# A change to a kernel

A Trainium2 kernel in Tile. Each change is traced through the code before it is run; then its result is given, and at the end why.

## The inputs

From the reference program:

~~~python
D_MODEL = 2048
BATCH = 1
SEQ = 256
DEPTH = 1
A_HEADS = 8
A_EXPAND = 128
A_HEAD_V = 128
A_WIDTH = A_HEADS * A_EXPAND
A_CHUNK = 16
B_GROUPS = ((128, 1), (512, 4), (2048, 16))
B_HEADS_PER_GROUP = 4
B_HEADS = B_HEADS_PER_GROUP * len(B_GROUPS)
B_HEAD_DIM = 64
B_WIDTH = B_HEADS * B_HEAD_DIM
B_OUT = B_HEADS_PER_GROUP * B_HEAD_DIM
C_WIDTH = 768
C_KERNEL = 31
REL_BUCKETS = 32
REL_MAX_DIST = 2048
D_FF = 4 * D_MODEL
N_BRANCH = 3
IN_SPLITS = (A_WIDTH, A_WIDTH, A_HEADS * A_HEAD_V, A_HEADS * A_HEAD_V,
             B_WIDTH, B_WIDTH, B_WIDTH, C_WIDTH, C_WIDTH)
IN_WIDTH = sum(IN_SPLITS)
EPS = 1e-6
MASK_VALUE = -1e30
TINY = 1e-30
CTX_LEN = 256
GRID_W = 64
MIX_WIDTH = D_MODEL
MLSTM_HEAD_DIM = 128
MLSTM_HEADS = (MIX_WIDTH // 2) // MLSTM_HEAD_DIM
MLSTM_WIDTH = MLSTM_HEADS * MLSTM_HEAD_DIM
MLSTM_CHUNK = 128
DIFF_V_DIM = 128
DIFF_QK_DIM = DIFF_V_DIM // 2
DIFF_HEADS = (MIX_WIDTH - MLSTM_WIDTH) // DIFF_V_DIM
DIFF_WIDTH = DIFF_HEADS * DIFF_V_DIM
def setup_inputs(seed=0):
    out = dict(first_inputs(seed))
    for name, value in second_inputs(seed + 1).items():
        if name != "x":
            out[name + "_2"] = value
    return out
def setup_inputs(seed=0):
    import zlib
    import numpy as np
    out = dict(_drawn_inputs(seed))
    spreads = {}
    factors = {'rel_bias': 3.021,
     'mix_norm_pre': 4.448,
     'mix_norm_post': 5.625,
     'b_gate': 8.0,
     'hgrn_norm_w': 7.965,
     'conv_b': 8.0,
     'conv_ln_g': 7.338,
     'conv_ln_b': 43.084,
     'mlp_norm_pre': 5.333,
     'mlp_norm_post': 5.621,
     'g_pre_mix_2': 4.424,
     'g_post_mix_2': 4.104,
     'conv_qk_b_2': 64.0,
     'g_mlstm_2': 6.732,
     'lambda_q1_2': 64.0,
     'lambda_k1_2': 64.0,
     'lambda_q2_2': 8.0,
     'lambda_k2_2': 8.0,
     'g_diff_2': 12.138,
     'g_pre_ffn_2': 3.035,
     'g_post_ffn_2': 4.204,
     'conv_ffn_b_2': 8.0}
    for name, (base, spread) in spreads.items():
        noise = np.random.default_rng([zlib.crc32(name.encode()), seed]).standard_normal(out[name].shape)
        drawn = base * np.exp(spread * noise) if base else spread * noise
        out[name] = __import__('jax').numpy.asarray(drawn.astype(out[name].dtype))
    for name, factor in factors.items():
        out[name] = (out[name] * factor).astype(out[name].dtype)
    return out
~~~

## The kernel

This version passes the check below. Parts that the changes do not touch are left out, as marked.

~~~python
import math
from collections import deque
from contextlib import ExitStack
import numpy as np
import concourse.bacc as _bacc
import concourse.bass as bass
import concourse.tile as tile
from concourse import mybir
from concourse.bass_utils import run_bass_kernel_spmd as _run
from concourse._compat import with_exitstack
F32 = mybir.dt.float32
F32R = mybir.dt.float32r
I32 = mybir.dt.int32
AF = mybir.ActivationFunctionType
ALU = mybir.AluOpType
AX = mybir.AxisListType
PSUM = bass.MemoryType.PSUM
DRAM = bass.MemoryType.DRAM
P = 128
D = 2048
KD = D // P
T = 256
EPS = 1e-6
TINY = 1e-30
NEG = -1e30
FIRST = 10_000_000
N_S, N_X = 57, 12
RATES = (0.4, 0.4, 0.7, 0.2)
A_HEADS, A_W = 8, 1024
B_GROUPS = ((128, 1), (512, 4), (2048, 16))
B_SLOTS, B_HD, B_W = 4, 64, 768
C_W, C_K = 768, 31
REL_BUCKETS, REL_MAX_DIST = 32, 2048
OFF_AQ, OFF_AF, OFF_AI, OFF_AG = 0, 1024, 2048, 3072
OFF_BQ, OFF_BV, OFF_CA, OFF_CG = 4096, 5632, 6400, 7168
D_FF = 8192
M_HEADS, M_HD, M_W = 8, 128, 1024
OFF_MQ, OFF_MK, OFF_MV, OFF_MO, OFF_MG = 0, 1024, 2048, 3072, 4096
OFF_DQ, OFF_DK, OFF_DV = 4128, 5152, 6176
D_HEADS, D_QK, D_V = 8, 64, 128
GRID_W, ROPE_BASE = 64, 10000.0
D_FF_2 = 5632
LAM_INIT = 0.8 - 0.6 * math.exp(0.0)
HG_LEVELS = (1, 2, 4, 8, 16, 32)
def _constants():
    i = np.arange(P)
    ident = np.eye(P, dtype=np.float32)
    anti = np.ascontiguousarray(ident[::-1])
    upper = (i[:, None] <= i[None, :]).astype(np.float32)
    rot = np.zeros((P, P), np.float32)
    for p in range(P):
        if (p % 32) < 16:
            rot[p + 16, p] = -1.0
        else:
            rot[p - 16, p] = 1.0
    cst = np.concatenate([ident, anti, upper, rot], axis=1)
    parts = []
    for m in HG_LEVELS:
        tq = np.array([b * 2 * m + m + e for b in range(64 // m) for e in range(m)])
        same = (i[:, None] // (2 * m)) == (tq[None, :] // (2 * m))
        parts.append((same & ((i[:, None] % (2 * m)) < m)).astype(np.float32))
    hmask = np.concatenate(parts, axis=1)
    row = np.repeat(np.arange(T // GRID_W, dtype=np.float32), GRID_W)
    col = np.tile(np.arange(GRID_W, dtype=np.float32), T // GRID_W)
    nf = D_QK // 4
    inv = (np.float32(ROPE_BASE) ** (-np.arange(nf, dtype=np.float32) / np.float32(nf))).astype(np.float32)
    ang = np.stack([row[:, None] * inv, col[:, None] * inv], axis=1)
    ang = np.stack([ang, ang], axis=2).reshape(T, D_QK).astype(np.float32)
    trig = np.concatenate([np.tile(np.cos(ang).T, (2, 1)), np.tile(np.sin(ang).T, (2, 1))], axis=1)
    d = np.arange(512) - 256
    dist = np.maximum(d, 0)
    exact = REL_BUCKETS // 2
    with np.errstate(divide="ignore"):
        lg = np.log(np.maximum(dist, 1).astype(np.float32) / np.float32(exact)) / np.float32(
            math.log(REL_MAX_DIST / exact)) * np.float32(REL_BUCKETS - exact)
    large = exact + lg.astype(np.int32)
    bucket = np.where(dist < exact, dist, np.clip(large, exact, REL_BUCKETS - 1))
    onehot = np.zeros((REL_BUCKETS + 1, 3, 512), np.float32)
    for g, (window, dil) in enumerate(B_GROUPS):
        ok = (d >= 0) & (d % dil == 0) & (d // dil <= window // dil)
        for e in range(512):
            onehot[bucket[e] if ok[e] else REL_BUCKETS, g, 511 - e] = 1.0
    i, j = i[:, None], i[None, :]
    tri = np.concatenate([i >= j, i > j, i < j], axis=1).astype(np.float32)
    return {"k_cst": cst, "k_trig": trig.astype(np.float32), "k_tri": tri, "k_hmask": hmask,
            "k_onehot": onehot.reshape(REL_BUCKETS + 1, 3 * 512)}
class _Net:
    def __init__(self, ctx, tc, I):
        self.tc, self.nc, self.I = tc, tc.nc, I
        pool = lambda name, **kw: ctx.enter_context(tc.tile_pool(name=name, bufs=1, **kw))
        self.const = pool("const")
        self.wp = pool("wp")
        self.dp = pool("dp")
        self.ps = pool("ps", space=PSUM)
        self.dr = pool("dr", space=DRAM)
        self.n = 0
        self.marks = []
        self.bg = deque()
        self.rate, self.count = 0.0, 0.0
    def nm(self, s):
        self.n += 1
        return f"{s}{self.n}"
    def mark(self, label):
        self.marks.append((self.n, label))
    def load(self, dst, src):
        self.tc.keep_in_program_order(self.nc.sync.dma_start(dst, src))
    def keep(self, shape, name, dt=F32):
        return self.const.tile(shape, dt, tag=name, name=name)
    def S(self, name, shape=(P, 2, T), dt=F32):
        return self.dp.tile(list(shape), dt, tag="S", bufs=N_S, name=self.nm(name))
    def S_list(self, name, n, shape=(P, 2, T), dt=F32):
        return [self.S(name, shape, dt) for _ in range(n)]
    def X(self, name, shape=(P, 2, T), dt=F32):
        return self.dp.tile(list(shape), dt, tag="X", bufs=N_X, name=self.nm(name))
    def small(self, name, shape, bufs=12):
        return self.dp.tile(list(shape), F32, tag="sm", bufs=bufs, name=self.nm(name))
    def mp(self, name, shape=(P, 512), dt=F32):
        return self.ps.tile(list(shape), dt, tag="mp", bufs=4, name=self.nm(name))
    def acc(self, name, shape=(P, 2, T)):
        return self.ps.tile(list(shape), F32, tag="acc", bufs=4, name=self.nm(name))
    def split(self, hi, lo, x):
        self.nc.scalar.activation(hi, x, AF.Copy)
        self.nc.vector.tensor_tensor(lo, x, hi, op=ALU.subtract)
    def tick(self):
        self.count += self.rate
        while self.bg and self.count >= 1.0:
            self.count -= 1.0
            self.bg.popleft()[1]()
        if not self.bg:
            self.count = 0.0
    def need(self, label):
        while any(l == label for l, _ in self.bg):
            self.bg.popleft()[1]()
    def weights(self, w, r0, c0, ncol, nk=2):
        tc, nc = self.tc, self.nc
        with tc.high_priority(offset=FIRST):
            raw = self.wp.tile([P, nk, ncol], F32, tag="raw", bufs=5, name=self.nm("raw"))
            wh = self.wp.tile([P, nk, ncol], F32R, tag="wh", bufs=3, name=self.nm("wh"))
            wl = self.wp.tile([P, nk, ncol], F32R, tag="wl", bufs=3, name=self.nm("wl"))
            nc.sync.dma_start(raw, w[r0:r0 + nk * P, c0:c0 + ncol].rearrange("(k p) n -> p k n", p=P))
            self.split(wh, wl, raw)
        self.tick()
        return wh, wl
    @staticmethod
    def at(x, k):
        return x[k // 2][:, k % 2, :] if isinstance(x, (list, tuple)) else x[:, k, :]
    def col_product(self, w, r0, c0, ncol, acts, evac, nk=KD):
        self.col_products([(w, r0, c0, ncol, evac)], acts, range(nk // 2))
    def col_products(self, jobs, acts, order=range(KD // 2)):
        nc = self.nc
        banks = {}
        order = list(order)
        for u in order:
            for j, (w, r0, c0, ncol, evac) in enumerate(jobs):
                nm = ncol // P
                wh, wl = self.weights(w, r0 + u * 2 * P, c0, ncol)
                for a, (xh, xl) in enumerate(acts):
                    for b in range((nm + 1) // 2):
                        if u == order[0]:
                            banks[j, a, b] = self.acc("ca")
                        ms = range(2 * b, min(2 * b + 2, nm))
                        for kk in range(2):
                            k = 2 * u + kk
                            for m in ms:
                                po = banks[j, a, b][:, m % 2, :]
                                cs = slice(m * P, m * P + P)
                                first = u == order[0] and kk == 0 and m == ms[0]
                                last = u == order[-1] and kk == 1 and m == ms[-1]
                                nc.tensor.matmul(po, wh[:, kk, cs], self.at(xh, k), start=first, stop=False)
                                nc.tensor.matmul(po, wh[:, kk, cs], self.at(xl, k), start=False, stop=False)
                                nc.tensor.matmul(po, wl[:, kk, cs], self.at(xh, k), start=False, stop=last)
        for (j, a, b), ps in banks.items():
            with self.tc.high_priority(offset=FIRST // 2):
                jobs[j][4](a, b, ps)
    def row_product(self, w, r0, c0, ncol, acts, evac, order=range(KD // 2)):
        nc = self.nc
        order = list(order)
        banks = [[self.acc("ra", (P, ncol)) for _ in range(2)] for _ in acts]
        for u in order:
            wh, wl = self.weights(w, r0 + u * 2 * P, c0, ncol)
            for a, (xh, xl) in enumerate(acts):
                for t in range(2):
                    ts = slice(t * P, t * P + P)
                    for kk in range(2):
                        k = 2 * u + kk
                        po = banks[a][t]
                        first, last = u == order[0] and kk == 0, u == order[-1] and kk == 1
                        h, l = self.at(xh, k)[:, ts], self.at(xl, k)[:, ts]
                        nc.tensor.matmul(po, h, wh[:, kk, :], start=first, stop=False)
                        nc.tensor.matmul(po, h, wl[:, kk, :], start=False, stop=False)
                        nc.tensor.matmul(po, l, wh[:, kk, :], start=False, stop=last)
        for a in range(len(acts)):
            for t in range(2):
                with self.tc.high_priority(offset=FIRST // 2):
                    evac(a, t, banks[a][t])
    def setup(self):
        nc, I = self.nc, self.I
        cst = self.keep([P, 4 * P], "cst")
        nc.sync.dma_start(cst, I["k_cst"])
        self.ident, self.anti, self.upper, self.rot = (cst[:, i * P:(i + 1) * P] for i in range(4))
        self.ones = self.keep([P, P], "ones")
        nc.vector.memset(self.ones, 1.0)
        self.eps = self.keep([P, 1], "eps")
        nc.vector.memset(self.eps, EPS)
# ... lines 205 to 213 left out
        ps = self.mp("pk", (P, P))
# ... lines 215 to 222 left out
    def rows(v):
        return v.rearrange("o (r c) -> (o r) c", c=P)
    def ada_block(self, w, c0, cs, finish, now):
        nc = self.nc
        accs = []
        def unit(u):
            def go():
                if u == 0:
                    for _ in cs:
                        accs.append(self.wp.tile([P, 512], F32, tag="aa", bufs=2, name=self.nm("aa")))
# ... lines 233 to 237 left out
                else:
                    tl = self.wp.tile([P, 2, 512], F32, tag="ar", bufs=2, name=self.nm("ar"))
# ... lines 240 to 252 left out
    def queue(self, label, units, now=False):
        for u in units:
            if now:
                u()
            else:
                self.bg.append((label, u))
# ... lines 259 to 276 left out
    def ada_rows(self, label, w, part, bias, post, c):
# ... lines 278 to 291 left out
        return out
    def spread(self, cols, n, name):
        nc = self.nc
        ps = self.mp(name, (P, n * P))
        for j in range(n):
            dg = self.X("dg", (P, P))
            nc.vector.tensor_scalar(dg, self.ident, cols[:, j:j + 1], None, op0=ALU.mult)
            nc.tensor.matmul(ps[:, j * P:(j + 1) * P], self.ones, dg, start=True, stop=True)
        return ps
# ... lines 301 to 303 left out
        ps = self.mp("ss", (P, n))
# ... lines 305 to 308 left out
        nc.scalar.activation(sd, ps, AF.Sqrt, bias=self.eps, scale=1.0 / count)
# ... lines 310 to 312 left out
    def rstd_rows(self, ss, count):
        nc = self.nc
        r = self.small("rr", (P, 1))
        nc.vector.tensor_reduce(r, ss, axis=AX.X, op=ALU.add)
        nc.scalar.activation(r, r, AF.Sqrt, bias=self.eps, scale=1.0 / count)
        nc.vector.reciprocal(r, r)
        return r
    def load_rows(self, src):
        x = [[self.S("x", (P, 512)) for _ in range(4)] for _ in range(2)]
        for t in range(2):
            for n in range(4):
                self.load(x[t][n], src[t * P:(t + 1) * P, n * 512:(n + 1) * 512])
        return x
    def store_rows(self, dst, x):
        for t in range(2):
            for n in range(4):
                self.nc.sync.dma_start(dst[t * P:(t + 1) * P, n * 512:(n + 1) * 512], x[t][n])
    def squares(self, x):
        ss = [self.small("ss", (P, 4)) for _ in range(2)]
        for t in range(2):
            for n in range(4):
                self.square_sum(x[t][n], ss[t][:, n:n + 1])
        return ss
    def square_sum(self, x, out):
        junk = self.X("sq", (P, 512))
        self.nc.scalar.activation(junk, x, AF.Square, accum_out=out)
# ... lines 339 to 374 left out
    def project(self, w, act, order, gw):
        nc = self.nc
        y = [[None] * 4 for _ in range(2)]
        ss = [self.small("ys", (P, 4)) for _ in range(2)]
        for n in range(4):
            def evac(a, t, ps):
                self.square_sum(ps, ss[t][:, n:n + 1])
                y[t][n] = self.S("y", (P, 512))
                nc.vector.tensor_tensor(y[t][n], ps, gw[n], op=ALU.mult)
            self.row_product(w, 0, n * 512, 512, [act], evac, order)
        return y, ss
    def down(self, w, g, G, u, y, ss, gw):
        nc = self.nc
        for n in range(4):
# ... lines 389 to 397 left out
            self.row_product(w, g * 1024, n * 512, 512, [u], evac, range(len(u[0])))
    def conv_columns(self, act):
        nc = self.nc
        w = self.I["w_in"][0]
        sg, u = [None] * 3, [None] * 3
        def gate(b0):
            def evac(a, b, ps):
                sg[b0 + b] = self.S("sg")
                nc.scalar.activation(sg[b0 + b], ps, AF.Sigmoid)
            return evac
        def glu(b0):
            def evac(a, b, ps):
                u[b0 + b] = self.S("u")
                nc.vector.tensor_tensor(u[b0 + b], ps, sg[b0 + b], op=ALU.mult)
            return evac
        self.col_products([(w, 0, OFF_CG, 512, gate(0)), (w, 0, OFF_CA, 512, glu(0))], [act])
        self.col_product(w, 0, OFF_CG + 512, 256, [act], gate(2))
        self.col_product(w, 0, OFF_CA + 512, 256, [act], glu(2))
        return u
    def conv_mix(self, u):
        nc = self.nc
        KC = C_W // P
        y = [self.S("cy") for _ in range(3)]
        for j in range(C_K):
            tap = C_K - 1 if j == 0 else j - 1
            s = C_K - 1 - tap
            for ct in range(KC):
                ui, yi = u[ct // 2][:, ct % 2, :], y[ct // 2][:, ct % 2, :]
                wc = self.conv_w[tap][:, ct:ct + 1]
                if j == 0:
                    nc.vector.tensor_scalar(yi, ui, wc, self.conv_b[:, ct:ct + 1], op0=ALU.mult, op1=ALU.add)
                else:
                    nc.vector.scalar_tensor_tensor(yi[:, s:], ui[:, :T - s], wc, yi[:, s:], op0=ALU.mult, op1=ALU.add)
        def total(tiles, scale, func, bias):
            ps = self.mp("cs", (P, 2))
            for t in range(2):
                for ct in range(KC):
                    nc.tensor.matmul(ps[:, t:t + 1], tiles[ct // 2][:, ct % 2, t * P:(t + 1) * P],
                                     self.ones[:, 0:1], start=(ct == 0), stop=(ct == KC - 1))
            c = self.small("cc", (P, 2))
            nc.scalar.activation(c, ps, func, bias=bias, scale=scale)
            return c
        mean = self.spread(total(y, 1.0 / C_W, AF.Copy, 0.0), 2, "cm")
        sq = []
        for i in range(3):
            for e in range(2):
                nc.vector.tensor_tensor(y[i][:, e, :], y[i][:, e, :], mean, op=ALU.subtract)
            q = self.X("cq")
            nc.scalar.activation(q, y[i], AF.Square)
            sq.append(q)
        sd = total(sq, 1.0 / C_W, AF.Sqrt, self.eps)
        rs = self.small("crs", (P, 2))
        nc.vector.reciprocal(rs, sd)
        R = self.spread(rs, 2, "cR")
        yc = self.S_list("yc", 3, dt=F32R), self.S_list("yc", 3, dt=F32R)
        for ct in range(KC):
            z = self.X("cz", (P, T))
            nc.vector.tensor_tensor(z, y[ct // 2][:, ct % 2, :], R, op=ALU.mult)
            nc.scalar.activation(z, z, AF.Silu, bias=self.ln_b[:, ct:ct + 1], scale=self.ln_g[:, ct:ct + 1])
            self.split(self.at(yc[0], ct), self.at(yc[1], ct), z)
        return yc
    def attn_bias(self):
        nc, I = self.nc, self.I
        H = 3 * B_SLOTS
        oh = self.X("oh", (REL_BUCKETS + 1, 512))
        tab = self.keep([REL_BUCKETS + 1, H], "tab")
        nc.vector.memset(tab, NEG)
        nc.sync.dma_start(tab[:REL_BUCKETS, :], I["rel_bias"])
        self.bias_dram = self.dr.tile([H, 512], F32, name="bias_dram")
        for g in range(3):
            if g:
                oh = self.X("oh", (REL_BUCKETS + 1, 512))
            self.load(oh, I["k_onehot"][:, g * 512:(g + 1) * 512])
            ps = self.mp("bt", (P, 512))
            nc.tensor.matmul(ps[:B_SLOTS, :], tab[:, g * B_SLOTS:(g + 1) * B_SLOTS], oh, start=True, stop=True)
            sb = self.X("bt", (B_SLOTS, 512))
            nc.scalar.activation(sb, ps[:B_SLOTS, :], AF.Copy)
            nc.sync.dma_start(self.bias_dram[g * B_SLOTS:(g + 1) * B_SLOTS, :], sb)
    def attn_columns(self, act):
        nc = self.nc
        w = self.I["w_in"][0]
        qk = [None] * 6
        v = {}
        def put(c):
            def evac(a, b, ps):
                i = 2 * c + b
                qk[i] = self.S("qk")
                nc.scalar.activation(qk[i], ps, AF.Copy, scale=B_HD ** -0.5 if i < 3 else 1.0)
            return evac
        def put_v(c, ncol):
            def evac(a, t, ps):
                v[c, t] = self.S("av", (P, ncol))
                nc.scalar.activation(v[c, t], ps, AF.Copy)
            return evac
        for c in range(3):
            self.col_product(w, 0, OFF_BQ + c * 512, 512, [act], put(c))
        self.row_product(w, 0, OFF_BV, 512, [act], put_v(0, 512))
        self.row_product(w, 0, OFF_BV + 512, 256, [act], put_v(1, 256))
        return qk, v
    def attn_mix(self, qk, v):
        nc = self.nc
        yb = self.S_list("yb", 1, dt=F32R), self.S_list("yb", 1, dt=F32R)
        po = None
        for j in range(B_SLOTS):
            bias = self.X("bi0", (P, 2, T)), self.X("bi1", (P, 1, T))
            for g in range(3):
                h = g * B_SLOTS + j
                src = self.bias_dram[h:h + 1, :]
                self.load(bias[g // 2][:, g % 2, :],
                          bass.AP(tensor=src.tensor, offset=src.offset, ap=[[1, P], [1, T]]))
            if j % 2 == 0:
                po = self.mp("ao", (P, T))
            pr = slice((j % 2) * 64, (j % 2) * 64 + 64)
            for t in range(2):
                n = (t + 1) * P
                ps = [self.mp("as", (P, 2, n)), self.mp("as", (P, 1, n))]
                lg = [self.X("al", (P, 2, n)), self.X("al", (P, 1, n))]
                mx = self.small("am", (P, 2))
                for i in range(2):
                    for g in range(2 * i, min(2 * i + 2, 3)):
                        h = g * B_SLOTS + j
                        hp = slice((h % 2) * 64, (h % 2) * 64 + 64)
                        q, k = qk[h // 4], qk[3 + h // 4]
                        e = (h // 2) % 2
                        nc.tensor.matmul(ps[i][:, g % 2, :], q[hp, e, t * P:(t + 1) * P], k[hp, e, :n],
                                         start=True, stop=False)
                        nc.tensor.matmul(ps[i][:, g % 2, :], self.anti, bias[i][:, g % 2, T - n:],
                                         start=False, stop=True)
                    nc.vector.tensor_reduce(mx[:, i:i + 1], ps[i], axis=AX.XY, op=ALU.max)
                nm = self.small("an", (P, 1))
                nc.vector.tensor_tensor(nm, mx[:, 0:1], mx[:, 1:2], op=ALU.max)
                nc.vector.tensor_scalar(nm, nm, -1.0, None, op0=ALU.mult)
                z = self.small("az", (P, 2))
                for i in range(2):
                    nc.scalar.activation(lg[i], ps[i], AF.Exp, bias=nm, accum_out=z[:, i:i + 1])
                r = self.small("ar", (P, 1))
                nc.vector.tensor_tensor(r, z[:, 0:1], z[:, 1:2], op=ALU.add)
                nc.vector.reciprocal(r, r)
                for i in range(2):
                    nc.vector.tensor_scalar(lg[i], lg[i], r, None, op0=ALU.mult)
                blocks = [(g, s) for g in range(3) for s in range(t + 1)]
                for c in range(0, len(blocks), 4):
                    grp = blocks[c:c + 4]
                    pt = self.mp("at", (P, 4, P))
                    for i, (g, s) in enumerate(grp):
                        nc.tensor.transpose(pt[:, i, :], lg[g // 2][:, g % 2, s * P:(s + 1) * P], self.ident)
                    st = self.X("ap", (P, 4, P))
                    nc.scalar.activation(st[:, :len(grp), :], pt[:, :len(grp), :], AF.Copy)
                    for i, (g, s) in enumerate(grp):
                        h = g * B_SLOTS + j
                        vt = v[0, s][:, h * 64:h * 64 + 64] if h < 8 else v[1, s][:, (h - 8) * 64:(h - 7) * 64]
                        nc.tensor.matmul(po[pr, t * P:(t + 1) * P], vt, st[:, i, :],
                                         start=(c == 0 and i == 0), stop=(c + i == len(blocks) - 1))
            if j % 2 == 1:
                z = self.X("ab", (P, T))
                nc.scalar.activation(z, po, AF.Copy)
                self.split(self.at(yb[0], j // 2), self.at(yb[1], j // 2), z)
        return yb
    def hgrn_bounds(self, logits):
        nc = self.nc
        n = A_W // P
        k = lambda s: self.keep([P, n], s)
        one, lb, om, la, l1, du = k("hg1"), k("hglb"), k("hgom"), k("hgla"), k("hgl1"), k("hgdu")
        nc.vector.tensor_tensor(one, logits, logits, op=ALU.subtract)
        nc.scalar.activation(one, one, AF.Exp)
        nc.vector.reciprocal(lb, one)
        nc.vector.tensor_tensor(one, one, lb, op=ALU.mult)
        nc.vector.tensor_tensor(lb, one, one, op=ALU.subtract)
        nc.vector.tensor_scalar(lb, lb, 0.0, None, op0=ALU.max)
        nc.vector.tensor_scalar(om, lb, -1.0, 1.0, op0=ALU.mult, op1=ALU.add)
        nc.vector.tensor_scalar(la, lb, TINY, float(2.0 ** 60), op0=ALU.add, op1=ALU.mult)
        nc.scalar.activation(la, la, AF.Ln)
        nc.vector.tensor_scalar(la, la, -60.0 * math.log(2.0), None, op0=ALU.add)
        nc.scalar.activation(l1, om, AF.Ln)
        nc.vector.tensor_tensor(du, l1, la, op=ALU.subtract)
        self.hg = dict(om=om, la=la, l1=l1, du=du)
    def hgrn_columns(self, act, grp):
        nc = self.nc
        w = self.I["w_in"][0]
        q, f, og, v = [None] * 2, [None] * 2, [None] * 2, [None] * 2
        def put(dst, func):
            def evac(a, b, ps):
                dst[b] = self.S("hq")
                nc.scalar.activation(dst[b], ps, func)
            return evac
        c = grp * 512
        self.col_product(w, 0, OFF_AF + c, 512, [act], put(f, AF.Copy))
        self.col_product(w, 0, OFF_AQ + c, 512, [act], put(q, AF.Silu))
        def put_v(a, t, ps):
            v[t] = self.S("hv", (P, 512))
            nc.scalar.activation(v[t], ps, AF.Copy)
        self.row_product(w, 0, OFF_AI + c, 512, [act], put_v)
        self.col_product(w, 0, OFF_AG + c, 512, [act], put(og, AF.Silu))
        return q, f, og, v
    def hgrn_pair(self, cols, grp, pr, ya):
        nc = self.nc
        q, z, og, v = cols[0][pr], cols[1][pr], cols[2][pr], cols[3]
        h0 = 4 * grp + 2 * pr
        hg = self.hg
        X = self.X
        t0, t1, Pt, k = X("h0"), X("h1"), X("hP"), X("hk")
        nc.vector.scalar_tensor_tensor(t0, z, -1.0, z, op0=ALU.mult, op1=ALU.max)
        nc.scalar.activation(t0, t0, AF.Exp, scale=-1.0)
        nc.scalar.activation(t0, t0, AF.Ln, bias=1.0)
        nc.vector.scalar_tensor_tensor(t1, z, 0.0, t0, op0=ALU.min, op1=ALU.subtract)
        nc.vector.tensor_tensor(k, t1, z, op=ALU.subtract)
        nc.scalar.activation(k, k, AF.Exp)
        for e in range(2):
            c = slice(h0 + e, h0 + e + 1)
            nc.vector.tensor_scalar(k[:, e, :], k[:, e, :], hg["om"][:, c], None, op0=ALU.mult)
            nc.vector.tensor_scalar(Pt[:, e, :], t1[:, e, :], hg["l1"][:, c], hg["la"][:, c], op0=ALU.add, op1=ALU.max)
            nc.vector.tensor_scalar(t1[:, e, :], t1[:, e, :], hg["du"][:, c], None, op0=ALU.add)
        nc.vector.scalar_tensor_tensor(t0, t1, -1.0, t1, op0=ALU.mult, op1=ALU.max)
        nc.scalar.activation(t0, t0, AF.Exp, scale=-1.0)
        nc.scalar.activation(t0, t0, AF.Ln, bias=1.0)
        nc.vector.tensor_tensor(Pt, Pt, t0, op=ALU.add)
        AT, Xs = X("hA"), X("hX")
        Kb = [X("hK"), X("hK")]
        ps = self.mp("hd", (P, 2, 2, P))
        for e in range(2):
            for t in range(2):
                ts = slice(t * P, t * P + P)
                nc.tensor.matmul(ps[:, e, t, :], k[:, e, ts], q[:, e, ts], start=True, stop=True)
        A4 = AT.rearrange("p h (t c) -> p (h t) c", t=2)
        nc.vector.tensor_tensor(A4, ps.rearrange("p h t c -> p (h t) c"),
                                self.ident.unsqueeze(1).broadcast_to([P, 4, P]), op=ALU.mult)
        nc.vector.memset(Xs, 0.0)
        for b in Kb:
            nc.scalar.activation(b, k, AF.Copy)
        ax = None
        for li, m in enumerate((1, 2, 4, 8, 16, 32, 64, 128)):
            nb = T // (2 * m)
            v4 = lambda x: x.rearrange("p h (b two m) -> p (h b) two m", two=2, m=m)
            q4, k4, P4, X4 = v4(q), v4(k), v4(Pt), v4(Xs)
            K = Kb[li % 2]
            eq = X("he", (P, 2, 2 * nb, m))
            nc.scalar.activation(eq[:, 0], P4[:, :, 1, :], AF.Exp)
            Q = X("hQ", (P, 2 * nb, m))
            nc.vector.tensor_tensor(Q, q4[:, :, 1, :], eq[:, 0], op=ALU.mult)
            if m == 1:
                pass
            else:
                nc.scalar.activation(eq[:, 1], X4[:, :, 0, :], AF.Exp)
                nc.vector.tensor_tensor(v4(K)[:, :, 0, :], k4[:, :, 0, :], eq[:, 1], op=ALU.mult)
            if m < 128:
                tB = P4[:, :, 1, m - 1:m].broadcast_to([P, 2 * nb, m])
                nc.vector.tensor_tensor(X4[:, :, 0, :], X4[:, :, 0, :], tB, op=ALU.add)
                tA = P4[:, :, 0, m - 1:m].broadcast_to([P, 2 * nb, m])
                nc.vector.tensor_tensor(P4[:, :, 1, :], P4[:, :, 1, :], tA, op=ALU.add)
            Qf = Q.rearrange("p b m -> p (b m)")
            ps = self.mp("hl", (P, 4, 64))
            if m < 128:
                for e in range(2):
                    for t in range(2):
                        i = 2 * e + t
                        nc.tensor.matmul(ps[:, i, :], K[:, e, t * P:(t + 1) * P], Qf[:, i * 64:i * 64 + 64],
                                         start=True, stop=True)
            if m < 64:
                for i in range(4):
                    o = A4[:, i, :].rearrange("p (b two m) -> p b two m", two=2, m=m)[:, :, 1, :]
                    mk = self.hmask[li].bitcast(I32).rearrange("p (b m) -> p b m", m=m)
                    nc.vector.copy_predicated(o, mk, ps[:, i, :].rearrange("p (b m) -> p b m", m=m))
            elif m == 64:
                nc.scalar.activation(A4[0:64, :, 64:128], ps[0:64], AF.Copy)
            else:
                pc = ps.rearrange("p a c -> p (a c)")
                for e in range(2):
                    nc.tensor.matmul(pc[:, e * P:(e + 1) * P], K[:, e, 0:P], Qf[:, e * P:(e + 1) * P],
                                     start=True, stop=True)
                ax = X("hx", (P, 2, P))
                nc.scalar.activation(ax, pc, AF.Copy)
        ps = self.mp("ho", (P, 2, T))
        for e in range(2):
            vs = slice((2 * pr + e) * P, (2 * pr + e + 1) * P)
            nc.tensor.matmul(ps[:, e, 0:P], v[0][:, vs], AT[:, e, 0:P], start=True, stop=True)
            nc.tensor.matmul(ps[:, e, P:T], v[0][:, vs], ax[:, e, :], start=True, stop=False)
            nc.tensor.matmul(ps[:, e, P:T], v[1][:, vs], AT[:, e, P:T], start=False, stop=True)
        sq = X("hs")
        nc.scalar.activation(sq, ps, AF.Square)
        o = X("hn")
        nc.scalar.activation(o, ps, AF.Identity, scale=self.hg_norm[:, 0:1])
        rc = self.rstd_cols([[sq[:, e, t * P:(t + 1) * P]] for e in range(2) for t in range(2)], P)
        R = self.spread(rc, 4, "hR")
        nc.vector.tensor_tensor(o, o, og, op=ALU.mult)
        nc.vector.tensor_tensor(o, o, R.rearrange("p (h t) -> p h t", h=2), op=ALU.mult)
        for y in ya:
            y.append(self.S("ya", dt=F32R))
        self.split(ya[0][-1], ya[1][-1], o)
    def branch(self, br, w_out, nk, act, yact, merged, last=None):
        nc = self.nc
        for n in range(4):
            sg = [None, None]
            def gate(a, b, ps):
                sg[b] = self.S("gt")
                for e in range(2):
                    k = br * KD + 4 * n + 2 * b + e
                    nc.scalar.activation(sg[b][:, e, :], ps[:, e, :], AF.Sigmoid, bias=self.b_gate[:, k:k + 1])
            def out(a, b, ps):
                i = 2 * n + b
                if merged[i] is None:
                    merged[i] = self.S("mg")
                    nc.vector.tensor_tensor(merged[i], ps, sg[b], op=ALU.mult)
                    return
                nc.vector.tensor_tensor(sg[b], ps, sg[b], op=ALU.mult)
                nc.vector.tensor_tensor(merged[i], merged[i], sg[b], op=ALU.add)
                if last is not None:
                    for m in last:
                        m.append(self.S("mh", dt=F32R))
                    self.split(last[0][i], last[1][i], merged[i])
            self.col_product(self.I["w_gate"][0], 0, br * D + n * 512, 512, [act], gate)
            self.col_product(w_out, 0, n * 512, 512, [yact], out, nk=nk)
    def first_block(self):
        nc, I, rows = self.nc, self.I, self.rows
        self.setup()
        x = self.load_rows(I["x"][0])
        c1, c2, cx = self.pack("p_c", [rows(I["c"]), rows(I["c_2"]), I["c_ctx_2"].rearrange("(r c) -> r c", c=P)])
        pc = self.keep([P, 3 * KD], "p_ca")
        for i, c in enumerate((c1, c2, cx)):
            nc.scalar.activation(pc[:, i * KD:(i + 1) * KD], c, AF.Silu)
        self.c1, self.c2, self.cx = (pc[:, i * KD:(i + 1) * KD] for i in range(3))
        b_ada, = self.pack("p_ba", [rows(I["b_ada"])])
        pre, self.b_gate, pre2 = self.pack("p_1", [rows(I[k]) for k in ("mix_norm_pre", "b_gate", "mlp_norm_pre")])
        k16 = lambda n: self.keep([P, KD], n)
        ss = self.squares(x)
        A1, sh1, A2, sh2 = k16("A1"), k16("sh1"), k16("A2"), k16("sh2")
        w_ada = I["w_ada"][0]
        self.ada_cols("a", w_ada, b_ada, pre, [self.c1], (0, [(A1, sh1)]), now=True)
        self.ada_cols("b", w_ada, b_ada, pre2, [self.c1], (3, [(A2, sh2)]))
        gw1 = self.ada_rows("b", w_ada, 2, I["b_ada"], I["mix_norm_post"], self.c1)
        act = self.pre_norm(x, ss, A1, sh1)
        cw = I["conv_w"].rearrange("o j (r c) -> (o j r) c", c=P)
        n = 20 * 6
        tap = self.pack("p_cw0", [cw[:n]])[0], self.pack("p_cw1", [cw[n:]])[0]
        self.conv_w = [tap[j // 20][:, (j % 20) * 6:(j % 20) * 6 + 6] for j in range(C_K)]
        self.conv_b, self.ln_g, self.ln_b, lb, self.hg_norm = self.pack("p_cb", [
            rows(I[k]) for k in ("conv_b", "conv_ln_g", "conv_ln_b", "hgrn_lb_logits", "hgrn_norm_w")])
        self.attn_bias()
        self.hgrn_bounds(lb)
        self.rate = RATES[0]
        self.mark("conv cols")
        u = self.conv_columns(act)
        self.mark("conv mix")
        yc = self.conv_mix(u)
        self.mark("attn cols")
        qk, v = self.attn_columns(act)
        self.mark("attn mix")
        yb = self.attn_mix(qk, v)
        hm = self.S("hmask", (P, 64 * len(HG_LEVELS)))
        self.load(hm, I["k_hmask"])
        self.hmask = [hm[:, 64 * i:64 * i + 64] for i in range(len(HG_LEVELS))]
        ya = [], []
        for g in range(2):
            self.mark(f"hgrn cols{g}")
            cols = self.hgrn_columns(act, g)
            self.mark(f"hgrn mix{g}")
            for pr in range(2):
                self.hgrn_pair(cols, g, pr, ya)
        merged = [None] * 8
        self.mark("gate c")
        self.branch(2, I["w_c_out"][0], 6, act, yc, merged)
        self.second_prepare()
        self.mark("gate b")
        self.branch(1, I["w_b_out"][0], 2, act, yb, merged)
        mg = [], []
        self.mark("gate a")
        self.branch(0, I["w_a_out"][0], 8, act, ya, merged, mg)
        self.need("b")
        self.mark("w_o")
        gw2 = self.ada_rows("c", w_ada, 5, I["b_ada"], I["mlp_norm_post"], self.c1)
        self.second_queue()
        x = self.load_rows(I["x"][0])
        y, ss = self.project(I["w_o"][0], mg, range(KD // 2), gw1)
        return x, self.post_norm(y, ss, x), A2, sh2, gw2
    def first_ffn(self, x, ss, A2, sh2, gw2, before_last):
        nc, I = self.nc, self.I
        self.mark("ffn1")
        self.rate = RATES[1]
        act = self.pre_norm(x, ss, A2, sh2)
        y = [[None] * 4 for _ in range(2)]
        ss = [self.small("ys", (P, 4)) for _ in range(2)]
        G = D_FF // 1024
        def up(g):
            uh, ul = [None] * 4, [None] * 4
            for c in range(2):
                def evac(a, b, ps):
                    r = self.X("re")
                    nc.scalar.activation(r, ps, AF.Relu)
                    nc.scalar.activation(r, r, AF.Square)
                    i = 2 * c + b
                    uh[i], ul[i] = self.S("uh", dt=F32R), self.S("ul", dt=F32R)
                    self.split(uh[i], ul[i], r)
                self.col_product(I["w_up"][0], 0, g * 1024 + c * 512, 512, [act], evac)
            return uh, ul
        us = up(0)
        for g in range(G):
            nxt = up(g + 1) if g + 1 < G else None
            if g == G - 1:
                self.need("c")
                before_last()
            self.down(I["w_down"][0], g, G, us, y, ss, gw2)
            us = nxt
        return x, self.post_norm(y, ss, x)
    def diff_lambda(self):
        nc, I = self.nc, self.I
        v = self.X("lv", (P, 4, D_QK))
        for i, n in enumerate(("lambda_q1_2", "lambda_k1_2", "lambda_q2_2", "lambda_k2_2")):
            self.load(v[:, i, :], I[n].broadcast_to([P, D_QK]))
        pr = self.X("lp", (P, 2, D_QK))
        nc.vector.tensor_tensor(pr[:, 0, :], v[:, 0, :], v[:, 1, :], op=ALU.mult)
        nc.vector.tensor_tensor(pr[:, 1, :], v[:, 2, :], v[:, 3, :], op=ALU.mult)
        e = self.small("le", (P, 2))
        nc.vector.tensor_reduce(e, pr, axis=AX.X, op=ALU.add)
        nc.scalar.activation(e, e, AF.Exp)
        self.lam = self.keep([P, 1], "lam")
        nc.vector.tensor_tensor(self.lam, e[:, 0:1], e[:, 1:2], op=ALU.subtract)
        nc.vector.tensor_scalar(self.lam, self.lam, LAM_INIT, None, op0=ALU.add)
    def diff_columns(self, lat, cx, grp):
        nc = self.nc
        w = self.I["w_in_2"][0]
        q, k, v = [None] * 2, [[None] * 2, [None] * 2], [[None] * 2, [None] * 2]
        cos = self.trig[:, 0:T].unsqueeze(1).broadcast_to([P, 2, T])
        sin = self.trig[:, T:2 * T].unsqueeze(1).broadcast_to([P, 2, T])
        def rope(ps, scale):
            o = self.S("dq")
            nc.scalar.activation(o, ps, AF.Copy, scale=scale)
            rt = self.mp("rt", (P, 2, T))
            nc.tensor.matmul(rt.rearrange("p e t -> p (e t)"), self.rot, o.rearrange("p e t -> p (e t)"),
                             start=True, stop=True)
            t = self.X("rp")
            nc.vector.tensor_tensor(t, rt, sin, op=ALU.mult)
            nc.vector.tensor_tensor(o, o, cos, op=ALU.mult)
            nc.vector.tensor_tensor(o, o, t, op=ALU.add)
            return o
        def put_q(a, b, ps):
            q[b] = rope(ps, D_QK ** -0.5)
        def put_k(a, b, ps):
            if a == 0:
                k[1][b] = rope(ps, 1.0)
            else:
                k[0][b] = self.S("dk")
                nc.scalar.activation(k[0][b], ps, AF.Copy)
        def put_v(a, t, ps):
            v[1 - a][t] = self.S("dv", (P, 512))
            nc.scalar.activation(v[1 - a][t], ps, AF.Copy)
        c = grp * 512
        self.col_product(w, 0, OFF_DQ + c, 512, [lat], put_q)
        self.col_product(w, 0, OFF_DK + c, 512, [lat, cx], put_k)
        self.row_product(w, 0, OFF_DV + c, 512, [lat, cx], put_v)
        return q, k, v
    def diff_pair(self, cols, grp, pr, dout):
        nc = self.nc
        q, k, v = cols
        po = self.mp("do", (P, 2, T))
        for e in range(2):
            vs = slice((2 * pr + e) * P, (2 * pr + e + 1) * P)
            for t in range(2):
                ts = slice(t * P, t * P + P)
                p, z = [None, None], self.small("dz", (P, 2))
                for c in range(2):
                    cp = slice(c * D_QK, (c + 1) * D_QK)
                    ps = self.mp("ds", (P, 2, T))
                    for i in range(2):
                        nc.tensor.matmul(ps[:, i, :], q[pr][cp, e, ts], k[i][pr][cp, e, :], start=True, stop=True)
                    nm = self.small("dm", (P, 1))
                    nc.vector.tensor_reduce(nm, ps, axis=AX.XY, op=ALU.max, negate=True)
                    p[c] = self.X("dp")
                    nc.scalar.activation(p[c], ps, AF.Exp, bias=nm, accum_out=z[:, c:c + 1])
                nc.vector.reciprocal(z, z)
                nc.vector.tensor_tensor(z[:, 1:2], z[:, 1:2], self.lam, op=ALU.mult)
                nc.vector.tensor_scalar(p[1], p[1], z[:, 1:2], None, op0=ALU.mult)
                nc.vector.scalar_tensor_tensor(p[0].rearrange("p a b -> p (a b)"), p[0].rearrange("p a b -> p (a b)"),
                                               z[:, 0:1], p[1].rearrange("p a b -> p (a b)"),
                                               op0=ALU.mult, op1=ALU.subtract)
                pt = self.mp("dt", (P, 4, P))
                for i in range(4):
                    nc.tensor.transpose(pt[:, i, :], p[0][:, i // 2, (i % 2) * P:(i % 2 + 1) * P], self.ident)
                st = self.X("dT", (P, 4, P))
                nc.scalar.activation(st, pt, AF.Copy)
                for i in range(4):
                    nc.tensor.matmul(po[:, e, ts], v[i // 2][i % 2][:, vs], st[:, i, :], start=(i == 0), stop=(i == 3))
        sq, o = self.X("dsq"), self.X("dn")
        nc.scalar.activation(sq, po, AF.Square)
        nc.scalar.activation(o, po, AF.Identity, scale=self.g_diff[:, 0:1])
        rc = self.rstd_cols([[sq[:, e, t * P:(t + 1) * P]] for e in range(2) for t in range(2)], P)
        R = self.spread(rc, 4, "dR")
        nc.vector.tensor_tensor(o, o, R.rearrange("p (h t) -> p h t", h=2), op=ALU.mult)
        for d in dout:
            d.append(self.S("dout", dt=F32R))
        self.split(dout[0][-1], dout[1][-1], o)
    def conv3(self, out, ps, w, b, c):
        nc = self.nc
        cc = slice(c, c + 1)
        nc.scalar.activation(out, ps, AF.Identity, bias=b[:, cc], scale=w[1][:, cc])
        nc.vector.scalar_tensor_tensor(out[:, 1:], ps[:, :T - 1], w[0][:, cc], out[:, 1:], op0=ALU.mult, op1=ALU.add)
        nc.vector.scalar_tensor_tensor(out[:, :T - 1], ps[:, 1:], w[2][:, cc], out[:, :T - 1],
                                       op0=ALU.mult, op1=ALU.add)
    def mlstm_gates(self, lat, cx):
        nc, I = self.nc, self.I
        H = M_HEADS
        bg = self.X("mb", (P, 4 * H))
        self.load(bg, I["b_gate_2"].rearrange("o a b -> o (a b)").broadcast_to([P, 4 * H]))
        Ig, Lf = self.keep([P, 4, 2 * H], "mI"), self.keep([P, 4, 2 * H], "mL")
        tri = self.X("tri", (P, 3 * P))
        self.load(tri, I["k_tri"])
        lower, slower, supper = (tri[:, i * P:(i + 1) * P] for i in range(3))
        wh, wl = self.weights(I["w_in_2"][0], 0, OFF_MG, 4 * H, KD)
        gp = self.mp("mgp", (P, 4, 4 * H))
        for i in range(4):
            xh, xl = (lat, cx)[i // 2]
            ts = slice((i % 2) * P, (i % 2) * P + P)
            for k in range(KD):
                h, l = self.at(xh, k)[:, ts], self.at(xl, k)[:, ts]
                nc.tensor.matmul(gp[:, i, :], h, wh[:, k, :], start=(k == 0), stop=False)
                nc.tensor.matmul(gp[:, i, :], h, wl[:, k, :], start=False, stop=False)
                nc.tensor.matmul(gp[:, i, :], l, wh[:, k, :], start=False, stop=(k == KD - 1))
        g = self.X("mg", (P, 4, 4, H))
        nc.vector.tensor_tensor(g.rearrange("p i a b -> p i (a b)"), gp, bg.unsqueeze(1).broadcast_to([P, 4, 4 * H]),
                                op=ALU.add)
        e = self.small("mf", (P, 4, H))
        for d in range(2):
            ds = slice(d * H, d * H + H)
            nc.vector.tensor_copy(Ig[:, :, ds], g[:, :, 2 * d, :])
            f = g[:, :, 2 * d + 1, :]
            nc.vector.scalar_tensor_tensor(e, f, -1.0, f, op0=ALU.mult, op1=ALU.max)
            nc.scalar.activation(e, e, AF.Exp, scale=-1.0)
            nc.scalar.activation(e, e, AF.Ln, bias=1.0)
            nc.vector.scalar_tensor_tensor(Lf[:, :, ds], f, 0.0, e, op0=ALU.min, op1=ALU.subtract)
        ps = self.mp("mF", (P, 4, 2 * H))
        f, b = slice(0, H), slice(H, 2 * H)
        plan = {(0, f): ((self.upper, 0),), (1, f): ((self.ones, 0), (self.upper, 1)),
                (1, b): ((lower, 1),), (0, b): ((self.ones, 1), (lower, 0)),
                (3, f): ((slower, 3),), (2, f): ((self.ones, 3), (slower, 2)),
                (2, b): ((supper, 2),), (3, b): ((self.ones, 2), (supper, 3))}
        for (i, d), terms in plan.items():
            for j, (m, src) in enumerate(terms):
                nc.tensor.matmul(ps[:, i, d], m, Lf[:, src, d], start=(j == 0), stop=(j == len(terms) - 1))
        self.mA = A = self.keep([P, 4, 2 * H], "mA")
        F = self.keep([P, 2, 2 * H], "mF")
# ... lines 936 to 938 left out
        M = self.X("mM", (H, 2, T))
# ... lines 940 to 957 left out
        ps = self.mp("mc", (P, 2, 2 * H))
# ... lines 959 to 966 left out
        ps = self.mp("mn", (P, 2, H))
# ... lines 968 to 972 left out
        ps = self.mp("mw", (H, T))
# ... lines 974 to 982 left out
    def mlstm_columns(self, lat, cx, grp):
        nc = self.nc
        w = self.I["w_in_2"][0]
        q, k, v, og = [None] * 2, [[None] * 2, [None] * 2], [[None] * 2, [None] * 2], [None] * 2
        def conv(ps, c):
            o = self.S("mq")
            for e in range(2):
                self.conv3(o[:, e, :], ps[:, e, :], self.qk_w, self.qk_b, c + e)
            nc.scalar.activation(o, o, AF.Silu)
            return o
        def put_q(a, b, ps):
            q[b] = conv(ps, 4 * grp + 2 * b)
        def put_k(a, b, ps):
            k[a][b] = conv(ps, 8 + 4 * grp + 2 * b)
        def put_v(a, t, ps):
            v[a][t] = self.S("mv", (P, 4, M_HD + 1))
            nc.scalar.activation(v[a][t][:, :, :M_HD], ps.rearrange("p (h e) -> p h e", h=4), AF.Copy)
            nc.vector.memset(v[a][t][:, :, M_HD:], 1.0)
        def put_o(a, b, ps):
            og[b] = self.S("mo")
            nc.scalar.activation(og[b], ps, AF.Sigmoid)
# ... lines 1004 to 1009 left out
    def mlstm_head(self, cols, grp, hi, mout):
        nc = self.nc
        q, k, v, og = cols
        H, h = M_HEADS, 4 * grp + hi
        b, e = hi // 2, hi % 2
# ... lines 1015 to 1025 left out
        for d in range(2):
            j = d * H + h
            A = lambda i: self.mA[:, i, j:j + 1]
# ... lines 1029 to 1077 left out
    def second_prepare(self):
        nc, I, rows = self.nc, self.I, self.rows
        self.b_mod, = self.pack("p_bm", [rows(I["b_mod_2"])])
        self.pre_mix, self.pre_ffn, self.qk_b = self.pack("p_2", [
            rows(I[k]) for k in ("g_pre_mix_2", "g_pre_ffn_2", "conv_qk_b_2")])
        qkw, gm, gd = self.pack("p_3", [I["conv_qk_w_2"].rearrange("o j (r c) -> (o j r) c", c=P),
                                        rows(I["g_mlstm_2"]), rows(I["g_diff_2"])])
        self.qk_w = [qkw[:, i * KD:(i + 1) * KD] for i in range(3)]
        self.g_mlstm = gm
        self.g_diff = self.keep([P, 1], "gdiff")
        nc.vector.tensor_scalar(self.g_diff, gd, 1.0 - LAM_INIT, None, op0=ALU.mult)
        cw = I["conv_ffn_w_2"].rearrange("o j (r c) -> o j r c", c=P)
        self.ff_w = [self.pack(f"p_f{j}", [cw[0, j]])[0] for j in range(3)]
        self.ff_b, = self.pack("p_fb", [rows(I["conv_ffn_b_2"])])
        self.diff_lambda()
    def second_queue(self):
        I, w = self.I, self.I["w_mod_2"][0]
        k16 = lambda n: self.keep([P, KD], n)
        v = self.v2 = {n: k16("v2" + n) for n in ("A1", "sh1", "cA", "csh", "A2", "sh2")}
        self.ada_cols("d", w, self.b_mod, self.pre_mix, [self.c2, self.cx],
                      (0, [(v["A1"], v["sh1"]), (v["cA"], v["csh"])]))
        v["gw1"] = self.ada_rows("e", w, 2, I["b_mod_2"], I["g_post_mix_2"], self.c2)
        self.ada_cols("e", w, self.b_mod, self.pre_ffn, [self.c2], (3, [(v["A2"], v["sh2"])]))
        v["gw2"] = self.ada_rows("f", w, 5, I["b_mod_2"], I["g_post_ffn_2"], self.c2)
    def context(self):
        self.need("d")
        x = self.load_rows(self.I["ctx_2"][0])
        self.cx_act = self.pre_norm(x, self.squares(x), self.v2["cA"], self.v2["csh"])
    def second_mix(self, x, xs):
        nc, I, v2 = self.nc, self.I, self.v2
        self.mark("second")
        lat = self.pre_norm(x, xs, v2["A1"], v2["sh1"])
        x_dram = self.dr.tile([T, D], F32, name="x_dram")
# ... lines 1111 to 1114 left out
        dout, mout = ([], []), ([], [])
        self.mark("diff cols")
        self.rate = RATES[2]
        cols = self.diff_columns(lat, cx, 0)
        for g in range(2):
            if g:
                cols = self.diff_columns(lat, cx, 1)
            self.mark("diff mix")
            for pr in range(2):
                self.diff_pair(cols, g, pr, dout)
            if g == 0:
                self.mark("mgates")
                self.mlstm_gates(lat, cx)
        for g in range(2):
            self.mark("mlstm cols")
            cols = self.mlstm_columns(lat, cx, g)
            self.mark("mlstm mix")
            for hi in range(4):
                if hi % 2 == 0:
                    for m in mout:
                        m.append(self.S("mout", dt=F32R))
                self.mlstm_head(cols, g, hi, mout)
        self.need("e")
        self.mark("w_out2")
        act = mout[0] + dout[0], mout[1] + dout[1]
        x = self.load_rows(x_dram)
        y, ss = self.project(I["w_out_2"][0], act, (4, 5, 6, 7, 0, 1, 2, 3), v2["gw1"])
        return x, self.post_norm(y, ss, x)
    def second_ffn(self, x, xs, out):
        nc, I, v2 = self.nc, self.I, self.v2
        self.mark("ffn2")
        self.rate = RATES[3]
        act = self.pre_norm(x, xs, v2["A2"], v2["sh2"])
# ... lines 1148 to 1150 left out
        KF = D_FF_2 // P
        def up(c):
            g, uh, ul = [None] * 2, [None] * 2, [None] * 2
            def gate(a, b, ps):
                g[b] = self.X("fg")
                for e in range(2):
                    self.conv3(g[b][:, e, :], ps[:, e, :], self.ff_w, self.ff_b, 4 * c + 2 * b + e)
                nc.scalar.activation(g[b], g[b], AF.Silu)
            def val(a, b, ps):
                t = self.X("fv")
                for e in range(2):
                    self.conv3(t[:, e, :], ps[:, e, :], self.ff_w, self.ff_b, KF + 4 * c + 2 * b + e)
                nc.vector.tensor_tensor(t, t, g[b], op=ALU.mult)
                uh[b], ul[b] = self.S("uh", dt=F32R), self.S("ul", dt=F32R)
                self.split(uh[b], ul[b], t)
# ... lines 1166 to 1168 left out
        def ups(g):
            r = [up(c) for c in range(2 * g, min(2 * g + 2, D_FF_2 // 512))]
            return [t for u in r for t in u[0]], [t for u in r for t in u[1]]
        G = (D_FF_2 // 512 + 1) // 2
# ... lines 1173 to 1181 left out
def tile_two_blocks(ctx: ExitStack, tc: tile.TileContext, ins: dict, out: bass.AP):
    net = _Net(ctx, tc, ins)
    r = net.first_block()
    x, xs = net.first_ffn(*r, before_last=net.context)
    x, xs = net.second_mix(x, xs)
    net.second_ffn(x, xs, out)
_INS = ["x", "c", "rel_bias", "hgrn_lb_logits", "w_ada", "b_ada", "mix_norm_pre", "mix_norm_post", "w_in", "w_gate",
# ... lines 1189 to 1193 left out
def kernel(**inputs):
# ... lines 1195 to 1198 left out
    aps = {n: nc.dram_tensor(n, a.shape, mybir.dt.from_np(a.dtype), kind="ExternalInput").ap()
# ... lines 1200 to 1202 left out
    out = nc.dram_tensor("out", (T, D), F32, kind="ExternalOutput").ap()
# ... lines 1204 to 1208 left out
~~~

## The check

Each version is built for the chip and then run in the instruction-level simulator with its race detector on. The run must end, and the outputs must be finite and agree with the reference within bounds. A version can fail by a data race, a semaphore race, a deadlock, NaN or inf, wrong values, a read of memory that it has not written, or a refusal by the build. The simulator fills memory that was never written with NaN and refuses most reads of bytes that still belong to an earlier tile. Tile gives a tile its slot at its first write; tiles of one tag take their slots in the order in which the code first writes them, while other ready work may be reordered; a deadlock over slots is found when the kernel is built.

## Change 1, to the kernel above

~~~diff
--- before.py
+++ after.py
@@ -24,7 +24,7 @@
 TINY = 1e-30
 NEG = -1e30
 FIRST = 10_000_000
-N_S, N_X = 57, 12
+N_S, N_X = 40, 12
 RATES = (0.4, 0.4, 0.7, 0.2)
 A_HEADS, A_W = 8, 1024
 B_GROUPS = ((128, 1), (512, 4), (2048, 16))
~~~

### Trace

1. The diff has one hunk, `N_S, N_X = 57, 12` to `40, 12`. It changes only `bufs=N_S` in `S`, the pool `dp`, tag "S". The tag has 40 slots where it had 57. A tile of `(P, 2, T)` or `(P, 512)` in F32 is 2048 bytes per partition. Tag "X", the PSUM tags, semaphores, shapes and indices are untouched.

2. Space. The tag shrinks by 17 slots of at least 2 KiB, at least 34 KiB per partition, so nothing can run out of SBUF because of this change. The one question left is whether more than 40 S tiles must be live at once. A tile's slot comes free only after its last reader, and tiles of one tag take slots in code order.

3. Activation sizes. `at(x, k)` reads `x[k // 2][:, k % 2, :]`, and KD = 16, so a 2048-wide activation as a list is 8 tiles hi plus 8 lo. `pre_norm` is left out, so its tag is not visible. The printed analogues (`mh`, `uh`, `ul`, `yc`, `ya`, `mout`) all allocate split F32R activations with `self.S`. The count of 16 for `act` rests on that pattern.

4. Early first block. `load_rows` makes 8 tiles and `act` 16: 24. The first x is dead after `pre_norm`, since it is reloaded before `project`. `conv_columns` adds sg and u, 6 tiles; `conv_mix` adds cy 3 and yc 6. About 31 at most, which fits.

5. hgrn, group 1. act 16, yc 6, yb 2, hmask 1, ya 4 from group 0, and cols q, f, og, v of 2 each = 8: 37. `hgrn_pair` appends 2 ya: 39. Does it exceed 40? Not on these tiles; `gw1` from `ada_rows` is not counted, since that allocation is left out.

6. Branch c, n = 3. merged 6, act 16, yc 6, yb 2, ya 8 = 38, and `sg` gives 40. `merged[6]` is written after the last yc matmul, so 6 slots are released by then. Branch a, n = 2: merged 4, mh 8, act 16, ya 8, sg 2 = 38. These fit exactly or nearly, again without `gw1`.

7. `project`. mg 16, x 8, y 8 = 32. It fits.

8. `first_ffn`. x holds 8 tiles to the end, because `return x, self.post_norm(y, ss, x)` takes it after the loop. act is 16, because `up(g + 1)` reads it through g = 6. `us = up(0)` writes uh 4 and ul 4: 8 + 16 + 8 = 32. At g = 0, `nxt = up(1)` writes 8 more: 40. All slots are now taken, before `down(0)`.

9. What can be released there? `us` is read by `self.row_product(w, g * 1024, n * 512, 512, [u], evac, range(len(u[0])))` for n = 0 to 3, so its tiles stay until the matmuls of n = 3. `nxt` is read only by the next `down`. act is needed by `up(2)`. x is needed at the end.

10. `down` must put results into `y`, the 2 × 4 list initialised to `None` and consumed by `post_norm`. Its evac is left out; `project` fills the same structure with `y[t][n] = self.S("y", (P, 512))`. If the same tag is used, the tile for n = 0 needs slot 41. The accumulators of n = 0 and n = 1 can fill the 4 "acc" banks, while n = 2 needs banks that only the evacuation of n = 0 frees. The evacuation waits for a slot that only n = 3 frees: a cycle. `gw2`, if in S, makes it tighter.

11. A second place, relying on fewer unseen lines. `diff_columns(lat, cx, 0)` has lat 16 and cx 16 live, since `mlstm_gates(lat, cx)`, `diff_columns(lat, cx, 1)` and `mlstm_columns(lat, cx, g)` read them later. It writes q 2, k 4, v 4, all printed as `self.S`: 42. `put_v` is the last writer; its final tiles find no slot, while q, k and the earlier v wait for `diff_pair`, which needs all of v. That closes a cycle with no last reader able to run.

12. Could this become stale data instead? Tile hands a slot over only after release and generates the waits, so a shortage stalls the allocation and does not overwrite a live tile. Races, wrong values and stale reads are thus not expected.

13. Weighing. The live set passes 40 in the first feed-forward block (42 or more) and again in the diff columns (42 or more). Both rest on `pre_norm` using tag S, which the printed pattern supports strongly. A slot deadlock found when the kernel is built is the forecast.

Verdict before the run: it deadlocks (chance of passing: 4 in 100).

### Result

The version deadlocked.

~~~text
DeadlockException: Deadlock detected!
Tile mh1554_9592 (needed by I-9594, InstTensorTensor from kernel.py::123) is waiting for a slot of tag 'S' of pool 'dp' (bufs=40); all of that tag's slots are held by gw1272_7476, gw1378_8214, gw1463_8884, gw1550_9556, hh175_603, hh179_615, hh185_631, hh189_643, hh195_659, hh199_671, hh205_687, hh209_699, hl176_604, hl180_616, hl186_632, hl190_644, hl196_660, hl200_672, hl206_688, hl210_700, mg1177_6765, mg1223_7130, mg1224_7132, mg1273_7503, mg1274_7505, mh1496_9174, mh1497_9175, mh1498_9180, mh1499_9181, mh1551_9585, mh1552_9586, mh1553_9591, ya1036_5834, ya1037_5835, ya1083_6031, ya1084_603 [cut]
Tile ca1604_9983 (needed by I-9984, InstMatmult from kernel.py::169) is waiting for a slot of tag 'acc' of pool 'ps' (bufs=4); all of that tag's slots are held by ca1558_9601, ca1559_9614, ca1586_9849, ca1587_9862.
Tile wh1613_10070 (needed by I-10073, InstActivation from kernel.py::122) is waiting for a slot of tag 'wh' of pool 'wp' (bufs=3); all of that tag's slots are held by wh1602_9978, wh1607_10010, wh1610_10040.
Tile raw1629_10225 (needed by I-10228, InstDMACopy from kernel.py::140) is waiting for a slot of tag 'raw' of pool 'wp' (bufs=5); all of that tag's slots are held by raw1612_10069, raw1615_10099, raw1618_10129, raw1621_10159, raw1624_10189.
Tile ar2017_12376 (needed by I-12377, InstDMACopy from kernel.py::240) is waiting for a slot of tag 'ar' of pool 'wp' (bufs=2); all of that tag's slots are held by ar1992_12238, ar2007_12318.
Tile aa1991_12237 (needed by I-12240, InstTensorScalarPtr from kernel.py::246) is waiting for a slot of tag 'aa' of pool 'wp' (bufs=2); all of that tag's slots are held by aa1753_10849, aa1902_11563.
If the tiles on a line above must be live at the same time, raise bufs= for their tag or give some of them another tag.
  line 1204, in kernel: with tile.TileContext(nc, schedule_with_timeline_sim=True) as tc:
~~~

## Why change 1 failed

Another version passed the same check. Against the failing version:

~~~diff
--- before.py
+++ after.py
@@ -24,7 +24,7 @@
 TINY = 1e-30
 NEG = -1e30
 FIRST = 10_000_000
-N_S, N_X = 40, 12
+N_S, N_X = 57, 12
 RATES = (0.4, 0.4, 0.7, 0.2)
 A_HEADS, A_W = 8, 1024
 B_GROUPS = ((128, 1), (512, 4), (2048, 16))
@@ -734,27 +734,30 @@
         self.attn_bias()
         self.hgrn_bounds(lb)
         self.rate = RATES[0]
-        self.mark("conv cols")
-        u = self.conv_columns(act)
-        self.mark("conv mix")
-        yc = self.conv_mix(u)
-        self.mark("attn cols")
-        qk, v = self.attn_columns(act)
-        self.mark("attn mix")
-        yb = self.attn_mix(qk, v)
         hm = self.S("hmask", (P, 64 * len(HG_LEVELS)))
         self.load(hm, I["k_hmask"])
         self.hmask = [hm[:, 64 * i:64 * i + 64] for i in range(len(HG_LEVELS))]
-        ya = [], []
-        for g in range(2):
-            self.mark(f"hgrn cols{g}")
-            cols = self.hgrn_columns(act, g)
-            self.mark(f"hgrn mix{g}")
-            for pr in range(2):
-                self.hgrn_pair(cols, g, pr, ya)
-        merged = [None] * 8
+        ya, merged, cols = ([], []), [None] * 8, [None, None]
+        self.mark("conv cols")
+        u = self.conv_columns(act)
+        self.mark("attn cols")
+        qk, v = self.attn_columns(act)
+        self.mark("conv mix")
+        yc = self.conv_mix(u)
+        self.mark("hgrn cols0")
+        cols[0] = self.hgrn_columns(act, 0)
+        self.mark("attn mix")
+        yb = self.attn_mix(qk, v)
+        self.mark("hgrn cols1")
+        cols[1] = self.hgrn_columns(act, 1)
+        self.mark("hgrn mix0")
+        for pr in range(2):
+            self.hgrn_pair(cols[0], 0, pr, ya)
         self.mark("gate c")
         self.branch(2, I["w_c_out"][0], 6, act, yc, merged)
+        self.mark("hgrn mix1")
+        for pr in range(2):
+            self.hgrn_pair(cols[1], 1, pr, ya)
         self.second_prepare()
         self.mark("gate b")
         self.branch(1, I["w_b_out"][0], 2, act, yb, merged)
~~~

The change leaves tag "S" 40 slots through `N_S, N_X = 40, 12`. The message stops at `mh1554`, the low half of `merged[3]`, in `branch(0, ...)` at n = 1. Held there: act 16 (hh 8, hl 8), gw 4, mg 5 (`merged[3]` to `merged[7]`), mh 7, and ya 8, which `hgrn_pair` implies since the list is cut after four: 40.

`self.split(last[0][i], last[1][i], merged[i])` needs slot 41 for `lo`. `merged[3]` is freed only after that subtract, which is its last read. act and ya are still needed by n = 2 and 3, the gw tiles by `project`, and the mh tiles by `project`. Nothing can release a slot. The accumulator, weight and ada tiles listed after it likely wait behind this stop.

The rule comes from the message: a tile waits until a slot of its tag is free. `N_S, N_X = 57, 12` removes the shortage and is a cure. The same `split` line stands in the passing kernel, protected by the 17 further slots. The reordering of the mixers is not needed for this fault.

On a chip. The build stops while the instructions are being ordered, so no program exists and nothing reaches a chip.

The trace in hindsight. Right mechanism, wrong first place. Step 2 set the right question, but steps 8 to 11 and 13 put the failure in `first_ffn` and `diff_columns`; the build stopped earlier, in `branch(0, ...)`. Step 6 passed over that place "again without `gw1`": its 38 at n = 2 becomes 42 with the four gw tiles, and the stop already comes at n = 1.

Step 7, "mg 16, x 8, y 8 = 32", is short: `project` also reads `gw[n]`, four tiles held at its start and one left at n = 3, when `y` fills, plus any tiles of gw2 already written. Step 4's "About 31 at most" passes over attention: act 16, yc 6, qk 6, v 4 and yb 2 are 34, which still fits.

The message settles that act (hh, hl) is in tag S, which step 3 inferred from printed analogues because `pre_norm` is left out, and that gw is too, which step 5 left open. Step 10 rests on the left-out evac of `down`. The shortages of steps 10 and 11 were not run at 40; the passing version has the same lines with 57 slots.

To carry over. When a change cuts the slots of a shared tag, add up the live tiles at each phase in code order, counting tiles made early by queued background work (here gw) and both halves of a split while its source is still held.
